# Weight streaming: each block load into the raw ring issued as two half-width DMAs, with the slot semaphore's completion counts rescaled

A Trainium2 kernel in raw Bass, reviewed for correctness before it was run.

## The reference

~~~python
import jax, jax.numpy as jnp
from jax import lax
import numpy as np
D_MODEL = 1024
BATCH = 1
SEQ = 256
DEPTH = 2
EPS = 1e-6
ROPE_THETA = 10000.0
N_BRANCH = 3
LRU_WIDTH = 512
LRU_BLOCKS = 8
LRU_BLOCK = LRU_WIDTH // LRU_BLOCKS
LRU_CONV = 4
LRU_C = 8.0
RET_HEADS = 8
RET_DK = 64
RET_DV = 64
RET_CHUNK = 128
MLA_HEADS = 8
MLA_Q_RANK = 384
MLA_KV_RANK = 256
MLA_NOPE = 64
MLA_ROPE = 32
MLA_V = 64
ATTN_BLOCK = 128
D_FF = 2816
FFN_CONV = 3
IN_SIZES = (LRU_WIDTH, LRU_WIDTH,
            RET_HEADS * RET_DK, RET_HEADS * RET_DK, RET_HEADS * RET_DV, RET_HEADS * RET_DV,
            MLA_Q_RANK, MLA_KV_RANK, MLA_ROPE,
            N_BRANCH * D_MODEL)
N_IN = (2 * LRU_WIDTH + 2 * RET_HEADS * RET_DK + 2 * RET_HEADS * RET_DV
        + MLA_Q_RANK + MLA_KV_RANK + MLA_ROPE + N_BRANCH * D_MODEL)
kernel_name = "hybrid_lru_retention_mla_convglu"
def rmsnorm(x, g):
    xf = x.astype(jnp.float32)
    y = xf * lax.rsqrt(jnp.mean(xf * xf, axis=-1, keepdims=True) + EPS)
    return (y * g.astype(jnp.float32)).astype(x.dtype)
def modulate(h, shift, scale):
    return h * (1.0 + scale[:, None, :]) + shift[:, None, :]
def causal_dwconv(x, w, b):
    k_w = w.shape[0]
    s = x.shape[1]
    xp = jnp.pad(x, ((0, 0), (k_w - 1, 0), (0, 0)))
    y = xp[:, k_w - 1:k_w - 1 + s] * w[k_w - 1] + b
    for k in range(k_w - 1):
        y = y + xp[:, k:k + s] * w[k]
    return y
def rope_tables(positions, dim):
    inv = ROPE_THETA ** (-jnp.arange(0, dim, 2, dtype=jnp.float32) / dim)
    ang = positions.astype(jnp.float32)[..., None] * inv
    return jnp.cos(ang), jnp.sin(ang)
def apply_rope(x, cos, sin):
    half = x.shape[-1] // 2
    x1, x2 = x[..., :half], x[..., half:]
    y = jnp.concatenate([x1 * cos - x2 * sin, x1 * sin + x2 * cos], axis=-1)
    return y.astype(x.dtype)
def split_cols(t):
    out = []
    start = 0
    for n in IN_SIZES:
        out.append(t[..., start:start + n])
        start += n
    return out
def rglru_branch(xb, gb, conv_w, conv_b, wa, ba, wx, bx, lam):
    bsz, s, _ = xb.shape
    xc = causal_dwconv(xb, conv_w, conv_b)
    xblk = xc.reshape(bsz, s, LRU_BLOCKS, LRU_BLOCK)
    r = jax.nn.sigmoid(jnp.einsum('bsnh,nhk->bsnk', xblk, wa).reshape(bsz, s, LRU_WIDTH) + ba)
    i = jax.nn.sigmoid(jnp.einsum('bsnh,nhk->bsnk', xblk, wx).reshape(bsz, s, LRU_WIDTH) + bx)
    log_a = -LRU_C * r.astype(jnp.float32) * jax.nn.softplus(-lam.astype(jnp.float32))
    a = jnp.exp(log_a)
    mult = jnp.sqrt(-jnp.expm1(2.0 * log_a))
    u = mult * (i * xc).astype(jnp.float32)
    def combine(p, q):
        a1, b1 = p
        a2, b2 = q
        return a1 * a2, a2 * b1 + b2
    _, h = lax.associative_scan(combine, (a, u), axis=1)
    return h.astype(xb.dtype) * jax.nn.gelu(gb)
def retention_branch(q, k, v, g, cos, sin):
    bsz, s, _ = q.shape
    nc = s // RET_CHUNK
    f32 = jnp.float32
    q = apply_rope(q.reshape(bsz, s, RET_HEADS, RET_DK), cos[:, :, None, :], sin[:, :, None, :]).astype(f32)
    k = apply_rope(k.reshape(bsz, s, RET_HEADS, RET_DK), cos[:, :, None, :], sin[:, :, None, :]).astype(f32)
    k = k * (RET_DK ** -0.5)
    v = v.reshape(bsz, s, RET_HEADS, RET_DV).astype(f32)
    log_gamma = jnp.log1p(-(2.0 ** (-5.0 - jnp.arange(RET_HEADS, dtype=f32))))
    idx = jnp.arange(RET_CHUNK, dtype=f32)
    diff = idx[:, None] - idx[None, :]
    causal = diff >= 0
    inner_decay = jnp.where(causal[None], jnp.exp(jnp.where(causal, diff, 0.0)[None] * log_gamma[:, None, None]), 0.0)
    kv_decay = jnp.exp((RET_CHUNK - 1.0 - idx)[None, :] * log_gamma[:, None])
    q_decay = jnp.exp((idx + 1.0)[:, None] * log_gamma[None, :])
    chunk_decay = jnp.exp(RET_CHUNK * log_gamma)
    qc = q.reshape(bsz, nc, RET_CHUNK, RET_HEADS, RET_DK)
    kc = k.reshape(bsz, nc, RET_CHUNK, RET_HEADS, RET_DK)
    vc = v.reshape(bsz, nc, RET_CHUNK, RET_HEADS, RET_DV)
    scores = jnp.einsum('bnchd,bnshd->bnhcs', qc, kc) * inner_decay
    y_inner = jnp.einsum('bnhcs,bnshe->bnche', scores, vc)
    kv = jnp.einsum('bnshd,bnshe,hs->nbhde', kc, vc, kv_decay)
    def step(state, kv_n):
        return state * chunk_decay[None, :, None, None] + kv_n, state
    _, s_prev = lax.scan(step, jnp.zeros((bsz, RET_HEADS, RET_DK, RET_DV), f32), kv)
    y_cross = jnp.einsum('bnchd,nbhde->bnche', qc, s_prev) * q_decay[None, None, :, :, None]
    y = (y_inner + y_cross).reshape(bsz, s, RET_HEADS, RET_DV)
    mu = jnp.mean(y, axis=-1, keepdims=True)
    var = jnp.mean(jnp.square(y - mu), axis=-1, keepdims=True)
    y = ((y - mu) * lax.rsqrt(var + EPS)).reshape(bsz, s, RET_HEADS * RET_DV).astype(g.dtype)
    return jax.nn.silu(g) * y
def mla_branch(cq, ckv, kr, q_norm_g, w_uq, kv_norm_g, w_ukv, cos, sin):
    bsz, s, _ = cq.shape
    dqk = MLA_NOPE + MLA_ROPE
    q = (rmsnorm(cq, q_norm_g) @ w_uq).reshape(bsz, s, MLA_HEADS, dqk)
    q_nope, q_rope = q[..., :MLA_NOPE], q[..., MLA_NOPE:]
    q_rope = apply_rope(q_rope, cos[:, :, None, :], sin[:, :, None, :])
    kvu = (rmsnorm(ckv, kv_norm_g) @ w_ukv).reshape(bsz, s, MLA_HEADS, MLA_NOPE + MLA_V)
    k_nope, v = kvu[..., :MLA_NOPE], kvu[..., MLA_NOPE:]
    k_rope = apply_rope(kr, cos, sin)
    q = jnp.concatenate([q_nope, q_rope], axis=-1)
    k = jnp.concatenate([k_nope, jnp.broadcast_to(k_rope[:, :, None, :], (bsz, s, MLA_HEADS, MLA_ROPE))], axis=-1)
    scale = dqk ** -0.5
    nb = s // ATTN_BLOCK
    qb = q.reshape(bsz, nb, ATTN_BLOCK, MLA_HEADS, dqk).transpose(1, 0, 2, 3, 4)
    key_idx = jnp.arange(s)
    def attend(args):
        q_blk, start = args
        sc = jnp.einsum('bqhd,bkhd->bhqk', q_blk, k).astype(jnp.float32) * scale
        q_idx = start + jnp.arange(ATTN_BLOCK)
        mask = key_idx[None, :] <= q_idx[:, None]
        sc = jnp.where(mask[None, None], sc, -1e30)
        p = jax.nn.softmax(sc, axis=-1).astype(v.dtype)
        return jnp.einsum('bhqk,bkhe->bqhe', p, v)
    o = lax.map(attend, (qb, jnp.arange(nb) * ATTN_BLOCK))
    return o.transpose(1, 0, 2, 3, 4).reshape(bsz, s, MLA_HEADS * MLA_V)
def mixer_sublayer(h, w_in, lru_conv_w, lru_conv_b, lru_wa, lru_ba, lru_wx, lru_bx, lru_lambda, lru_wo,
                   ret_wo, mla_q_norm_g, mla_w_uq, mla_kv_norm_g, mla_w_ukv, mla_wo, w_out,
                   cos_r, sin_r, cos_m, sin_m):
    bsz, s, _ = h.shape
    t = h @ w_in
    lru_x, lru_g, ret_q, ret_k, ret_v, ret_g, mla_cq, mla_ckv, mla_kr, gate_logits = split_cols(t)
    y_lru = rglru_branch(lru_x, lru_g, lru_conv_w, lru_conv_b, lru_wa, lru_ba, lru_wx, lru_bx, lru_lambda) @ lru_wo
    y_ret = retention_branch(ret_q, ret_k, ret_v, ret_g, cos_r, sin_r) @ ret_wo
    y_mla = mla_branch(mla_cq, mla_ckv, mla_kr, mla_q_norm_g, mla_w_uq, mla_kv_norm_g, mla_w_ukv, cos_m, sin_m) @ mla_wo
    gates = jax.nn.sigmoid(gate_logits).reshape(bsz, s, N_BRANCH, D_MODEL)
    merged = gates[:, :, 0] * y_lru + gates[:, :, 1] * y_ret + gates[:, :, 2] * y_mla
    return merged @ w_out
def conv_glu(h, w_up, conv_w, conv_b, w_down):
    up = causal_dwconv(h @ w_up, conv_w, conv_b)
    u, g = up[..., :D_FF], up[..., D_FF:]
    return (jax.nn.gelu(g) * u) @ w_down
def setup_inputs(seed: int = 0) -> dict:
    key = jax.random.key(seed)
    ks = jax.random.split(key, 32)
    f32 = jnp.float32
    L = DEPTH
    def dense(k, shape, fan_in, gain=1.0):
        return jax.random.normal(k, shape, f32) * (gain * fan_in ** -0.5)
    def gain(k, shape):
        return 1.0 + 0.05 * jax.random.normal(k, shape, f32)
    def bias(k, shape):
        return 0.02 * jax.random.normal(k, shape, f32)
    offs = jax.random.randint(ks[2], (BATCH, 1), 0, 4096, dtype=jnp.int32)
    positions = (offs + jnp.arange(SEQ, dtype=jnp.int32)[None, :]).astype(jnp.int32)
    a_c = jax.random.uniform(ks[12], (L, LRU_WIDTH), f32, minval=0.9, maxval=0.999)
    a_base = a_c ** (1.0 / LRU_C)
    lru_lambda = jnp.log(a_base) - jnp.log1p(-a_base)
    return {
        "x": jax.random.normal(ks[0], (BATCH, SEQ, D_MODEL), f32),
        "c": jax.random.normal(ks[1], (BATCH, D_MODEL), f32),
        "positions": positions,
        "ada_w": dense(ks[3], (L, D_MODEL, 6 * D_MODEL), D_MODEL, 0.5),
        "ada_b": bias(ks[4], (L, 6 * D_MODEL)),
        "mix_pre_g": gain(ks[5], (L, D_MODEL)),
        "mix_post_g": gain(ks[6], (L, D_MODEL)),
        "w_in": dense(ks[7], (L, D_MODEL, N_IN), D_MODEL),
        "lru_conv_w": dense(ks[8], (L, LRU_CONV, LRU_WIDTH), LRU_CONV),
        "lru_conv_b": bias(ks[9], (L, LRU_WIDTH)),
        "lru_wa": dense(ks[10], (L, LRU_BLOCKS, LRU_BLOCK, LRU_BLOCK), LRU_BLOCK),
        "lru_ba": bias(ks[11], (L, LRU_WIDTH)),
        "lru_wx": dense(ks[13], (L, LRU_BLOCKS, LRU_BLOCK, LRU_BLOCK), LRU_BLOCK),
        "lru_bx": bias(ks[14], (L, LRU_WIDTH)),
        "lru_lambda": lru_lambda,
        "lru_wo": dense(ks[15], (L, LRU_WIDTH, D_MODEL), LRU_WIDTH),
        "ret_wo": dense(ks[16], (L, RET_HEADS * RET_DV, D_MODEL), RET_HEADS * RET_DV),
        "mla_q_norm_g": gain(ks[17], (L, MLA_Q_RANK)),
        "mla_w_uq": dense(ks[18], (L, MLA_Q_RANK, MLA_HEADS * (MLA_NOPE + MLA_ROPE)), MLA_Q_RANK),
        "mla_kv_norm_g": gain(ks[19], (L, MLA_KV_RANK)),
        "mla_w_ukv": dense(ks[20], (L, MLA_KV_RANK, MLA_HEADS * (MLA_NOPE + MLA_V)), MLA_KV_RANK),
        "mla_wo": dense(ks[21], (L, MLA_HEADS * MLA_V, D_MODEL), MLA_HEADS * MLA_V),
        "w_out": dense(ks[22], (L, D_MODEL, D_MODEL), D_MODEL),
        "ffn_pre_g": gain(ks[23], (L, D_MODEL)),
        "ffn_post_g": gain(ks[24], (L, D_MODEL)),
        "ffn_w_up": dense(ks[25], (L, D_MODEL, 2 * D_FF), D_MODEL),
        "ffn_conv_w": dense(ks[26], (L, FFN_CONV, 2 * D_FF), FFN_CONV),
        "ffn_conv_b": bias(ks[27], (L, 2 * D_FF)),
        "ffn_w_down": dense(ks[28], (L, D_FF, D_MODEL), D_FF),
    }
def reference(x, c, positions, ada_w, ada_b, mix_pre_g, mix_post_g, w_in, lru_conv_w, lru_conv_b,
              lru_wa, lru_ba, lru_wx, lru_bx, lru_lambda, lru_wo, ret_wo, mla_q_norm_g, mla_w_uq,
              mla_kv_norm_g, mla_w_ukv, mla_wo, w_out, ffn_pre_g, ffn_post_g, ffn_w_up, ffn_conv_w,
              ffn_conv_b, ffn_w_down):
    cos_r, sin_r = rope_tables(positions, RET_DK)
    cos_m, sin_m = rope_tables(positions, MLA_ROPE)
    c_act = jax.nn.silu(c)
    for l in range(DEPTH):
        mod = c_act @ ada_w[l] + ada_b[l]
        sh_m, sc_m, g_m, sh_f, sc_f, g_f = jnp.split(mod, 6, axis=-1)
        h = modulate(rmsnorm(x, mix_pre_g[l]), sh_m, sc_m)
        y = mixer_sublayer(h, w_in[l], lru_conv_w[l], lru_conv_b[l], lru_wa[l], lru_ba[l], lru_wx[l],
                           lru_bx[l], lru_lambda[l], lru_wo[l], ret_wo[l], mla_q_norm_g[l], mla_w_uq[l],
                           mla_kv_norm_g[l], mla_w_ukv[l], mla_wo[l], w_out[l],
                           cos_r, sin_r, cos_m, sin_m)
        x = x + g_m[:, None, :] * rmsnorm(y, mix_post_g[l])
        h = modulate(rmsnorm(x, ffn_pre_g[l]), sh_f, sc_f)
        y = conv_glu(h, ffn_w_up[l], ffn_conv_w[l], ffn_conv_b[l], ffn_w_down[l])
        x = x + g_f[:, None, :] * rmsnorm(y, ffn_post_g[l])
    return x
_drawn_inputs = setup_inputs
def setup_inputs(seed=0):
    import zlib
    import numpy as np
    out = dict(_drawn_inputs(seed))
    spreads = {}
    factors = {'lru_conv_b': 76.712,
     'lru_ba': 200.0,
     'lru_bx': 200.0,
     'mla_q_norm_g': 8.0,
     'mla_kv_norm_g': 7.324,
     'ffn_post_g': 2.817,
     'ffn_conv_b': 5.142,
     'lru_wa': 31.56,
     'lru_lambda': 22.224,
     'lru_conv_w': 8.0,
     'lru_wx': 8.0,
     'lru_wo': 8.0}
    for name, (base, spread) in spreads.items():
        noise = np.random.default_rng([zlib.crc32(name.encode()), seed]).standard_normal(out[name].shape)
        drawn = base * np.exp(spread * noise) if base else spread * noise
        out[name] = __import__('jax').numpy.asarray(drawn.astype(out[name].dtype))
    for name, factor in factors.items():
        out[name] = (out[name] * factor).astype(out[name].dtype)
    return out
~~~

## The kernel before

This version passed the check below.

Parts that the change does not touch are left out, as marked.

~~~python
from contextlib import ExitStack
import numpy as np
import concourse.bass as bass
from concourse import mybir
P = 128
F32 = mybir.dt.float32
F32R = mybir.dt.float32r
I32 = mybir.dt.int32
ACT = mybir.ActivationFunctionType
ALU = mybir.AluOpType
AX_X = mybir.AxisListType.X
EPS = 1e-6
ROPE_THETA = 10000.0
LRU_C = 8.0
RING = 3
HEADS = 8
TINY = 2.0 ** -115
class Sig:
    def __init__(self, sem, per_layer):
        self.s = sem
        self.n = per_layer
    def at(self, l, k):
# ... lines 23 to 53 left out
VECTORS = [
# ... lines 55 to 60 left out
COL = {name: ch * P + sum(n for _, n in vecs[:i]) for ch, vecs in enumerate(VECTORS) for i, (name, _) in enumerate(vecs)}
NPAR = 2 * P + 56
def vectors(inputs):
    L = inputs["ada_b"].shape[0]
# ... lines 65 to 75 left out
BW = 256
# ... lines 77 to 109 left out
def weight_block(w, k0, k, c0, cols):
    block = np.asarray(w)[:, P * k0:P * (k0 + k), c0:c0 + cols]
    L = block.shape[0]
    return block.reshape(L, k, P, cols).transpose(0, 2, 1, 3).reshape(L, P, k * cols)
def weight_blocks(inputs):
    blocks = {}
    mixer = [weight_block(inputs[array], *where) for _, array, *where in mixer_plan()]
    blocks["mixer_blocks"] = np.concatenate(mixer, axis=2)
    up, down = inputs["ffn_w_up"], inputs["ffn_w_down"]
    blocks["up_blocks"] = np.stack([weight_block(up, 0, up.shape[1] // P, c0, BW) for c0 in range(0, up.shape[2], BW)], axis=1)
    blocks["down_blocks"] = np.stack([weight_block(down, k0, 2, 0, down.shape[2]) for k0 in range(0, down.shape[1] // P, 2)], axis=1)
    return blocks
def trunk_kernel(nc, A, consts, out):
    L, N_ADA, D = A["ada_rows"].shape
    T = A["x"].shape[1]
    DK = D // P
    TC = T // P
    FF = BW * A["down_blocks"].shape[1]
    NFF = FF // P
    W, QR, KVR, DQK = 512, 384, 256, 96
    WK = W // P
    QK, KVK = QR // P, KVR // P
    NCONST = consts.shape[1]
    assert (D, T, FF, W, QR, KVR, DQK) == (1024, 256, 2816, 512, 384, 256, 96)
    SCALE = DQK ** -0.5
    mixer_blocks = []
    J = {}
    width = 0
    for name, _, _, k, _, cols in mixer_plan():
        J[name] = len(mixer_blocks)
        mixer_blocks.append((width, k, cols))
        width += k * cols
    NM = len(mixer_blocks)
    PAIRS = NFF // 2
    NB = NM + 3 * PAIRS
# ... lines 145 to 149 left out
    END = NB - 5
    for j, like in ((END, 7), (END + 1, 6), (END + 2, 8), (END + 3, 7), (END + 4, 6)):
        SLOT[j] = SLOT[NB - 3 - like]
    assert SLOT[:RING] == list(range(RING)) and SLOT[-RING:] == [1, 2, 0]
    NTH = [SLOT[:j].count(SLOT[j]) for j in range(NB)]
    USES = [SLOT.count(s) for s in range(RING)]
    def previous(j):
        before = [b for b in range(j) if SLOT[b] == SLOT[j]]
        return before[-1] if before else max(b for b in range(NB) if SLOT[b] == (SLOT[j] + 1) % RING) - NB
    def at_slot(l, j):
        return (SLOT[j] + l) % RING
    ctx = ExitStack()
    with ctx:
        def sb(name, shape, dt=F32):
            return ctx.enter_context(nc.sbuf_tensor(name, shape, dt))
        def sem(name):
            return ctx.enter_context(nc.semaphore(name))
        def sig(name, per_layer):
            return Sig(sem(name), per_layer)
        PS = ctx.enter_context(nc.psum_tensor("banks", [P, 8, 512], F32))
        raw = sb("raw", [P, RING, 2048])
        w_hi = sb("w_hi", [P, RING, 2048], F32R)
        w_lo = sb("w_lo", [P, RING, 2048], F32R)
        x = sb("x", [P, TC, D])
        h32 = sb("h32", [P, DK, T])
        sb("space_a", [P, 1])
        h_hi = sb("h_hi", [P, DK, T], F32R)
        h_lo = sb("h_lo", [P, DK, T], F32R)
        sb("space_b", [P, 40])
        adw = sb("adw", [P, 2, D])
        cbc = sb("cbc", [P, D])
        ccol = sb("ccol", [P, 3, DK])
        mraw = sb("mraw", [P, 3 * DK])
        grow = sb("grow", [P, D])
        cst = sb("cst", [P, NCONST])
        cosr, sinr = sb("cosr", [P, T]), sb("sinr", [P, T])
        cosm, sinm = sb("cosm", [P, T]), sb("sinm", [P, T])
        par = sb("par", [P, L, NPAR])
        mod = sb("mod", [P, 24])
        hscale = sb("hscale", [P, DK])
        gcol = sb("gcol", [P, DK])
        st = sb("st", [P, 16])
        sums, part = sb("sums", [P, 2, TC, 2]), sb("part", [P, 2, TC])
        diag = sb("diag", [P, TC, P])
        lat_sd, lat_rc = sb("lat_sd", [P, 4]), sb("lat_rc", [P, 4])
        var_sd, var_rc = sb("var_sd", [P, 2, 8]), sb("var_rc", [P, 2, 8])
        smax, sneg = sb("smax", [P, TC, 2]), sb("sneg", [P, TC, 2])
        ssum, srec = sb("ssum", [P, TC, HEADS]), sb("srec", [P, TC, HEADS])
        spt = sb("spt", [P, 8, 2 * WK])
        vsum = sb("vsum", [P, 64])[:, 0:TC * HEADS].rearrange("p (c h) -> p c h", h=HEADS)
        AB = sb("AB", [P, 8, T])
        CD = sb("CD", [P, 8, T])
        EF = sb("EF", [P, 8, T])
        tmp = sb("tmp", [P, 5, T])
        lat = sb("lat", [P, 5, T])
        pbuf = sb("pbuf", [P, 2, 384])
        ptb = sb("ptb", [P, 2, 384])
        kr = sb("kr", [P, T])
        rot_tmp = pbuf[:].rearrange("p a b -> p (a b)")[:, 0:2 * T].rearrange("p (a b) -> p a b", a=2)
        rs2 = ptb[:, :, 0:T]
        decays = grow[:].rearrange("p (a b) -> p a b", b=T)
        o_home = [sb(n, [P, k * T + 64], F32R) for n, k in (("oa_hi", 4), ("oa_lo", 4), ("ob_hi", 5), ("ob_lo", 5))]
        def o_views(start):
            return [t[:, start:start + k * T].rearrange("p (k t) -> p k t", t=T) for t, k in zip(o_home, (4, 4, 5, 5))]
        oa_hi, oa_lo, ob_hi, ob_lo = o_views(8)
        la_hi, la_lo, lb_hi, lb_lo = o_views(0)
        wbd = sb("wbd", [P, 2, 4, P])
        pos_i = kr[:].bitcast(I32)
        def piece(i, n=P):
            return cst[:, i:i + n]
        NFIRST = 2 * P + 5
        ident, ones = piece(0), piece(P)
        inv_ret, inv_mla, eps, q_eps, tiny = (piece(2 * P + i, 1) for i in range(5))
        center, mean64, rot_r, rot_m = (piece(NFIRST + P * i) for i in range(4))
        c0 = NFIRST + 4 * P
        decay = cst[:, c0:c0 + HEADS * T].rearrange("p (h t) -> p h t", h=HEADS)
        mask = piece(c0 + HEADS * T, 3 * P)
        col = {**COL, "-8sp": P + 120, "8sp": P + 124}
        def PC(l, name, i=0, n=1):
            return par[:, l, col[name] + i:col[name] + i + n]
        raw_in = [sem(f"raw_in{s}") for s in range(RING)]
        hi_ready = sig("hi_ready", NB)
        lo_ready = sig("lo_ready", NB)
        blk_used = sig("blk_used", NB)
        NT = 3 * DK
        ADA0 = 2 * DK
        c_in, cst_in, pos_in, x_in, vec_in = (sem(n) for n in ("c_in", "cst_in", "pos_in", "x_in", "vec_in"))
        tables_in = sem("tables_in")
        ada_in = [sem(f"ada_in{i}") for i in range(ADA0 // 2 + 1)]
        cbc_ps, cbc_ev = sem("cbc_ps"), sem("cbc_ev")
        ada0_used, ada0_red, wbd_zero = sem("ada0_used"), sem("ada0_red"), sem("wbd_zero")
        mod0_evac, mod0_ready = sem("mod0_evac"), sem("mod0_ready")
        sig_c, c_ready, pro = sem("sig_c"), sem("c_ready"), sem("pro_dve")
        st_zero = sem("st_zero")
        ang_ready, trig_ready = sem("ang_ready"), sem("trig_ready")
        sp_a, sp_d = sem("sp_act"), sem("sp_dve")
        adw_in = [sem(f"adw_in{i}") for i in range(2)]
        ada_red = sig("ada_red", 2 * NT)
        tick, sp_tick = sem("pool_tick"), sem("sp_tick")
        mod_evac, mod_ready = sig("mod_evac", 2), sig("mod_ready", 2)
        gate_evac, gcol_ready = sig("gate_evac", 2), sig("gcol_ready", 2)
        x_ready = sig("x_ready", 8)
        n_ss, n_pt, n_sq, n_rs, n_dg = sig("n_ss", 8), sig("n_pt", 4), sig("n_sq", 4), sig("n_rs", 4), sig("n_dg", 4)
        n_tp, n_ha, n_hd, n_hi, n_lo = (sig(n, 8) for n in ("n_tp", "n_ha", "n_hd", "n_hi", "n_lo"))
        grow_ps, grow_ev = sig("grow_ps", 4), sig("grow_ev", 4)
        y_ps = sig("y_ps", 6)
        p_ss, p_pt, p_sq, p_rs, p_y = sig("p_ss", 8), sig("p_pt", 4), sig("p_sq", 4), sig("p_rs", 4), sig("p_y", 8)
        wbd_in = sig("wbd_in", 64)
        v_ps, v_ev = sig("v_ps", 1), sig("v_ev", 4)
        g_th, g_ev = sig("g_th", 2), sig("g_ev", 2)
        rot_ps, rot_t, rot_c, rope = sig("rot_ps", 4), sig("rot_t", 4), sig("rot_c", 4), sig("rope", 4)
        rs_ps, rs_p, rs_av = sig("rs_ps", 8), sig("rs_p", 8), sig("rs_av", 8)
        rv_sq, rv_ps, rv_sd, rv_rc, rv_x, rv_bc = (sig(n, 2) for n in ("rv_sq", "rv_ps", "rv_sd", "rv_rc", "rv_x", "rv_bc"))
        r_yn, r_o, r_ohi, r_olo = sig("r_yn", 2), sig("r_o", 2), sig("r_ohi", 2), sig("r_olo", 2)
        lx_c0, lx_c, lg_ev = sig("lx_c0", 2), sig("lx_c", 12), sig("lg_ev", 2)
        lr_ps, lr_ev = sig("lr_ps", 4), sig("lr_ev", 2)
        l_at, l_aa, l_v = sig("l_at", 2), sig("l_aa", 1), sig("l_v", 1)
        l_mult, l_ix, l_u, l_h, l_o = sig("l_mult", 1), sig("l_ix", 1), sig("l_u", 1), sig("l_h", 4), sig("l_o", 1)
        l_ohi, l_olo = sig("l_ohi", 1), sig("l_olo", 1)
        c_sq = sig("c_sq", 3)
        cq_hi, cq_lo, ckv_ev = sig("cq_hi", 2), sig("cq_lo", 2), sig("ckv_ev", 2)
        cs_ps, cs_sd, cs_rc, cs_bc = (sig(n, 1) for n in ("cs_ps", "cs_sd", "cs_rc", "cs_bc"))
        cn, cn_hi, cn_lo = sig("cn", 1), sig("cn_hi", 1), sig("cn_lo", 1)
        uq_ps, uq_ev = sig("uq_ps", 2), sig("uq_ev", 2)
        uk_ps, uk_ev = sig("uk_ps", 2), sig("uk_ev", 2)
        uv_ps, uv_ev = sig("uv_ps", 1), sig("uv_ev", 2)
        kt_ps, kt_t, kt_c, kt = (sig(n, 1) for n in ("kt_ps", "kt_t", "kt_c", "kt"))
        qt_ps, qt_t, qt_c, qt = (sig(n, 1) for n in ("qt_ps", "qt_t", "qt_c", "qt"))
        s_ps, s_m, s_max, s_neg = (sig(n, 4) for n in ("s_ps", "s_m", "s_max", "s_neg"))
        s_e, s_tp, s_tev, s_av = (sig(n, 4) for n in ("s_e", "s_tp", "s_tev", "s_av"))
        s_rc, s_n, m_tp = sig("s_rc", 1), sig("s_n", 2), sig("m_tp", 2)
        m_ohi, m_olo = sig("m_ohi", 2), sig("m_olo", 2)
        my_ps, mg_ps = sig("my_ps", 6), sig("mg_ps", 6)
        mg_th, mg_y, m_acc = sig("mg_th", 12), sig("mg_y", 12), sig("m_acc", 12)
        m_hi, m_lo = sig("m_hi", 4), sig("m_lo", 4)
        up_c0, up_c1, up_c = sig("up_c0", 2 * PAIRS), sig("up_c1", 2 * PAIRS), sig("up_c", 2 * PAIRS)
        f_gl, f_t, f_hi, f_lo = (sig(n, PAIRS) for n in ("f_gl", "f_t", "f_hi", "f_lo"))
        out_done = sem("out_done")
        def ada0_buf(t):
            def half(b, i):
                return b[:, 4 * i:4 * i + 4, :].rearrange("p a b -> p (a b)")
            return (raw[:, 1, 0:D], raw[:, 1, D:2 * D], raw[:, 2, 0:D], raw[:, 2, D:2 * D], half(EF, 0), half(EF, 1), half(AB, 0),
                    half(AB, 1), half(CD, 0), half(CD, 1), grow[:], half(h32, 1), adw[:, 0, :], adw[:, 1, :],
                    half(lat, 0), half(tmp, 0))[t]
        ON_PE = (0, 2, 8, 10)
        def ada0_landed(n):
            return (ada_in[n // 2], 32) if n < 14 else (ada_in[n - 7], 16)
        ACT_BANK, DVE_BANK = ((4, 5), (0, 1)), ((6, 7), (3, 2))
        def h_step(l, n, c, half):
            return 2 * half + c + 1 if l == 0 and n < 2 else 2 * n + half + 1
        def hidden_tile(i):
            hi, lo, n = (lb_hi, lb_lo, 0) if i is PAIRS - 1 else (la_hi, la_lo, 2) if i is PAIRS - 2 else (la_hi, la_lo, 0)
            return [t[:, n:n + 2, :].rearrange("p a b -> p (a b)") for t in (hi, lo)]
        def slot_in(l, j):
            return raw_in[at_slot(l, j)]
        def landed(l, j, more=0):
            earlier = sum(USES[(at_slot(l, j) - l0) % RING] for l0 in range(l))
            return slot_in(l, j), more + 16 * (earlier + NTH[j] + 1)
        def product_done(eng, l, j):
            eng.wait_ge(blk_used.s, blk_used.at(l, RING + j + 1))
        def y_bank(m):
            return (0, 7)[m % 2]
        def gate_bank(m):
            return 4 if m == 0 else (6, 5)[m % 2]
        def block_shape(t, l, j):
            _, k, cols = mixer_blocks[j]
            return t[:, at_slot(l, j), 0:k * cols].rearrange("p (k n) -> p k n", k=k)
        def load_mixer_block(queue, l, j):
            at, k, cols = mixer_blocks[j]
            return queue.dma_start(raw[:, at_slot(l, j), 0:k * cols], A["mixer_blocks"][l, :, at:at + k * cols])
        def kv_parts(t, l, j, packed):
            v = t[:, at_slot(l, j), :].bitcast(F32) if packed == "read" else t[:, at_slot(l, j), :]
            if packed:
                v = v.rearrange("p (k two h n) -> p k two h n", k=KVK, two=2, h=HEADS)
                return [v[:, :, i] for i in range(2)]
            v = v.rearrange("p (k h two n) -> p k h two n", k=KVK, two=2, h=HEADS)
            return [v[:, :, :, i] for i in range(2)]
        def uq_parts(t, l, j, packed):
            v = t[:, at_slot(l, j), 0:QK * 4 * DQK]
            if packed == "read":
                v = v.bitcast(F32)
            if packed:
                v = v.rearrange("p (k n) -> p k n", k=QK)
                nope = v[:, :, 0:2 * P].rearrange("p k (h n) -> p k h n", h=4)
                odd, even = (v[:, :, 2 * P + 64 * i:2 * P + 64 * i + 64].rearrange("p k (h n) -> p k h n", h=2) for i in range(2))
            else:
                v = v.rearrange("p (k h n) -> p k h n", k=QK, h=4)
                nope, odd, even = v[:, :, :, 0:64], v[:, :, 1:4:2, 64:DQK], v[:, :, 0:4:2, 64:DQK]
            return [nope, odd, even]
        def rope_rows(h):
            r = (64 if h % 2 == 0 else 0) + 32 * (h % 4 // 2)
            return slice(r, r + 32)
        def ffn_shape(t, slot, kind):
            k = 2 if kind == "down" else DK
            return t[:, slot, :].rearrange("p (k n) -> p k n", k=k)
        blk = ctx.enter_context(nc.Block())
        @blk.sync
        def _(sp):
            sp.dma_start(ccol[:, 0, :], A["c_cols"]).then_inc(c_in, 16)
            sp.dma_start(cst[:, 0:NFIRST], consts[:, 0:NFIRST]).then_inc(cst_in, 16)
            sp.dma_start(x[:], A["x"].rearrange("o (c p) d -> p (o c) d", p=P)).then_inc(x_in, 16)
            for n in range(ADA0):
                row = D * (n % 2) + P * (n // 2)
                src = A["ada_first"][ON_PE.index(n)] if n in ON_PE else A["ada_rows"][0, row:row + P, :]
                sp.dma_start(ada0_buf(n), src).then_inc(ada0_landed(n)[0], 16)
                if n == 3:
                    sp.dma_start(par[:, 0, 2 * P:], A["vectors"][:, 0, 2 * P:]).then_inc(vec_in, 16)
                if n == 7:
                    load_mixer_block(sp, 0, 0).then_inc(slot_in(0, 0), 16)
            for l in range(L):
                for j in range(NM):
                    if l == 0 and j == 0:
                        continue
                    if l > 0 or previous(j) >= 0:
                        sp.wait_ge(lo_ready.s, lo_ready.at(l, RING + previous(j) + 1))
                    if l == 0 and j in (1, 2):
                        sp.wait_ge(ada0_used, j)
                        sp.wait_ge(ada0_red, j)
                    sp.sem_inc(sp_tick, 1)
                    load_mixer_block(sp, l, j).then_inc(slot_in(l, j), 16)
                    if l == 0 and j == 2:
                        sp.dma_start(pos_i, A["positions"][0, :].partition_broadcast(P)).then_inc(pos_in, 16)
                        sp.dma_start(par[:, 0, 0:2 * P], A["vectors"][:, 0, 0:2 * P]).then_inc(vec_in, 16)
                        sp.dma_start(par[:, 1, :], A["vectors"][:, 1, :]).then_inc(vec_in, 16)
                    if j == 4:
                        sp.wait_ge(wbd_zero, 1)
                        for m, name in enumerate(("lru_wa", "lru_wx")):
                            for b in range(2):
                                blockw = A[name][bass.ds(l, 1)].rearrange("a (i b) h k -> (a b) h i k", b=2)[b]
                                sp.dma_start(wbd[64 * b:64 * b + 64, m, :, 64 * b:64 * b + 64], blockw).then_inc(wbd_in.s, 16)
                def load(j_wait, j, src):
                    sp.wait_ge(lo_ready.s, lo_ready.at(l, j_wait))
                    sp.sem_inc(sp_tick, 1)
                    sp.dma_start(raw[:, at_slot(l, j), :], src.rearrange("a p n -> p (a n)")).then_inc(slot_in(l, j), 16)
                def load_last(j, src):
                    load(RING + previous(j) + 1, j, src)
                def up(part, i):
                    return A["up_blocks"][l, bass.ds(i + PAIRS * (1 - part), 1)]
                def down(i):
                    return A["down_blocks"][l, bass.ds(i, 1)]
                load(NM + 1, NM, up(0, 0))
                load(NM + 2, NM + 1, up(1, 0))
                with sp.Fori(1, PAIRS - 2) as i:
                    load(3 * i + NM, NM + 2, up(0, i))
                    load(3 * i + NM + 1, NM + 3, up(1, i))
                    load(3 * i + NM + 2, NM + 4, down(i - 1))
                for j, i in ((END - 2, PAIRS - 2), (END, PAIRS - 1)):
                    load_last(j, up(0, i))
                    load_last(j + 1, up(1, i))
                for d in range(3):
                    load_last(END + 2 + d, down(PAIRS - 3 + d))
            out_v = out.rearrange("o (c p) d -> p (o c) d", p=P)
            for n in range(2 * TC):
                c, cols = n // 2, slice(512 * (n % 2), 512 * (n % 2) + 512)
                sp.wait_ge(x_ready.s, x_ready.at(L, n + 1))
                sp.dma_start(out_v[:, c, cols], x[:, c, cols]).then_inc(out_done, 16)
            sp.wait_ge(out_done, 32 * TC)
        @blk.gpsimd
        def _(pool):
            pool.sem_inc(lo_ready.s, RING)
            pool.sem_inc(blk_used.s, RING)
            nc.gpsimd.memset(wbd[:], 0.0).then_inc(wbd_zero, 1)
            ada_v = A["ada_rows"].rearrange("l (t p) d -> p (l t) d", p=P)
            TILES = 2 * NT * L - ADA0
            assert TILES % 2 == 0
            def load(n, slot):
                pool.dma_start(adw[:, slot, :], ada_v[:, bass.ds(n + ADA0, 1), :].rearrange("p a d -> p (a d)")).then_inc(adw_in[slot], 16)
            pool.wait_ge(ada0_red, ADA0 - len(ON_PE))
            pool.wait_ge(ada0_used, len(ON_PE))
            pool.wait_ge(hi_ready.s, hi_ready.at(0, 4))
            load(0, 0)
            load(1, 1)
            with pool.Fori(0, TILES // 2 - 1) as it:
                for slot in range(2):
                    pool.wait_ge(ada_red.s, it * 2 + (1 + slot))
                    pool.sem_inc(tick, 1)
                    load(it * 2 + (2 + slot), slot)
        @blk.scalar
        def _(act):
            A_ = nc.scalar.activation
            act.wait_ge(c_in, 16)
            A_(ccol[:, 1, :], ccol[:, 0, :], ACT.Sigmoid).then_inc(sig_c, 1)
            act.wait_ge(sig_c, 1)
            A_(pbuf[:, 1, 376:384], ccol[:, 1, :], ACT.Sqrt)
            for i in range(2):
                act.wait_ge(cbc_ps, i + 1)
                A_(cbc[:, 512 * i:512 * i + 512], PS[:, i, :], ACT.Copy).then_inc(cbc_ev, 1)
            act.wait_ge(x_in, 16)
            act.sem_inc(x_ready.s, 2 * TC)
            def sines(first):
                act.wait_ge(ang_ready, 1 + first // 2)
                for t in (sinr, cosr, sinm, cosm)[first:first + 2]:
                    A_(t[:], t[:], ACT.Sin).then_inc(trig_ready, 1)
            def softplus_exp():
                act.wait_ge(sp_d, 2)
                A_(spt[:, 2], spt[:, 1], ACT.Exp, scale=-1.0).then_inc(sp_a, 1)
            def softplus_log():
                act.wait_ge(sp_d, 3)
                A_(spt[:, 4], spt[:, 3], ACT.Ln).then_inc(sp_a, 1)
            def slot_free(l, j):
                if j == J[("gate", 2, 1)]:
                    act.wait_ge(mg_ps.s, mg_ps.at(l, 4))
                elif l > 0 or previous(j) >= 0:
                    act.wait_ge(blk_used.s, blk_used.at(l, RING + previous(j) + 1))
            def split_hi(l, j, dst, src):
                act.wait_ge(*landed(l, j))
                slot_free(l, j)
                A_(dst, src, ACT.Copy).then_inc(hi_ready.s, 1)
            def split_block(l, j):
                if j == J[("c", 2)]:
                    r = block_shape(raw, l, j)
                    d = w_hi[:, at_slot(l, j), :].rearrange("p (k n) -> p k n", k=DK)
                    act.wait_ge(*landed(l, j))
                    slot_free(l, j)
                    A_(d[:, :, 0:P], r[:, :, 0:P], ACT.Copy)
                    A_(d[:, :, P:2 * P].rearrange("p k (q n) -> p k q n", q=4),
                       r[:, :, P:P + 32].unsqueeze(2).to_broadcast([P, DK, 4, 32]), ACT.Copy).then_inc(hi_ready.s, 1)
                elif j == J[("ukv", 0)]:
                    act.wait_ge(*landed(l, j))
                    slot_free(l, j)
                    for d, r in zip(kv_parts(w_hi, l, j, True), kv_parts(raw, l, j, False)):
                        a = A_(d, r, ACT.Copy)
                    a.then_inc(hi_ready.s, 1)
                elif j in (J[("uq", 0)], J[("uq", 1)]):
                    act.wait_ge(*landed(l, j))
                    slot_free(l, j)
                    for d, r in zip(uq_parts(w_hi, l, j, True), uq_parts(raw, l, j, False)):
                        a = A_(d, r, ACT.Copy)
                    a.then_inc(hi_ready.s, 1)
                elif j < NM:
                    split_hi(l, j, block_shape(w_hi, l, j), block_shape(raw, l, j))
                else:
                    split_hi(l, j, w_hi[:, at_slot(l, j), :], raw[:, at_slot(l, j), :])
            def square(l, n, c, half):
                cols = slice(512 * half, 512 * half + 512)
                first = l == 0 and n < 2
                junk = ((pbuf, ptb) if first else (lat, tmp))[c][:].rearrange("p a b -> p (a b)")[:, 0:512] if first else                     (lat, tmp)[c][:].rearrange("p a b -> p (a b)")[:, cols]
                act.wait_ge(x_ready.s, x_ready.at(l, 2 * n + half + 1))
                A_(junk, x[:, c, cols], ACT.Square, accum_out=sums[:, 0, c, half:half + 1]).then_inc(n_ss.s, 1)
                act.wait_ge(n_ss.s, n_ss.at(l, 2 * n + half + 1))
                if half == 0:
                    A_(part[:, 0, c:c + 1], sums[:, 0, c, 0:1], ACT.Identity, scale=1.0 / D, bias=eps).then_inc(n_pt.s, 1)
                else:
                    act.wait_ge(n_pt.s, n_pt.at(l, n + 1))
                    A_(st[:, 2 + c:3 + c], sums[:, 0, c, 1:2], ACT.Sqrt, scale=1.0 / D, bias=part[:, 0, c:c + 1]).then_inc(n_sq.s, 1)
            def modulate(l, n, c, half):
                cs = slice(P * c, P * c + P)
                act.wait_ge(n_tp.s, n_tp.at(l, 2 * n + half + 1))
                for i in range(2):
                    k = 4 * half + i
                    a = A_(h32[:, k, cs], PS[:, ACT_BANK[c][half], P * i:P * i + P], ACT.Identity,
                           scale=hscale[:, k:k + 1], bias=mod[:, k:k + 1])
                a.then_inc(n_ha.s, 1)
            def h_high(l, n, c, half):
                cs, ks = slice(P * c, P * c + P), slice(4 * half, 4 * half + 4)
                act.wait_ge(n_ha.s, n_ha.at(l, h_step(l, n, c, half)))
                act.wait_ge(n_hd.s, n_hd.at(l, h_step(l, n, c, half)))
                A_(h_hi[:, ks, cs], h32[:, ks, cs], ACT.Copy).then_inc(n_hi.s, 1)
            def post_square(l, ph, c, half):
                n = 2 * ph + c
                if (c, half) == (1, 1):
                    product_done(act, l, NM - 1 if ph == 0 else NB - 1)
                else:
                    act.wait_ge(y_ps.s, y_ps.at(l, 3 * ph + 2 * c + half + 1))
                junk = (CD, AB)[c][:].rearrange("p a b -> p (a b)")[:, 512 * half:512 * half + 512]
                A_(junk, PS[:, 2 * c + half, :], ACT.Square, accum_out=sums[:, 1, c, half:half + 1]).then_inc(p_ss.s, 1)
                act.wait_ge(p_ss.s, p_ss.at(l, 2 * n + half + 1))
                if half == 0:
                    A_(part[:, 1, c:c + 1], sums[:, 1, c, 0:1], ACT.Identity, scale=1.0 / D, bias=eps).then_inc(p_pt.s, 1)
                else:
                    act.wait_ge(p_pt.s, p_pt.at(l, n + 1))
                    A_(st[:, 8 + c:9 + c], sums[:, 1, c, 1:2], ACT.Sqrt, scale=1.0 / D,
                       bias=part[:, 1, c:c + 1]).then_inc(p_sq.s, 1)
            def half_end(l, ph, first):
                post_square(l, ph, 0, 0)
                post_square(l, ph, 0, 1)
                if l == L - 1 and ph == 1:
                    post_square(l, ph, 1, 0)
                    post_square(l, ph, 1, 1)
                    return
                l2, n = (l, 2) if ph == 0 else (l + 1, 0)
                square(l2, n, 0, 0)
                square(l2, n, 0, 1)
                post_square(l, ph, 1, 0)
                post_square(l, ph, 1, 1)
                act.wait_ge(mod_ready.s, mod_ready.at(l, ph + 2))
                if ph == 0:
                    modulate(l2, n, 0, 0)
                    square(l2, n + 1, 1, 0)
# ... lines 539 to 577 left out
            for l in range(L):
# ... lines 579 to 595 left out
                def lru_gates(i):
# ... lines 597 to 602 left out
                    a.then_inc(lr_ev.s, 1)
                def gained(dst, src, name, i):
                    return A_(dst, src, ACT.Copy, scale=PC(l, name, i))
                product_done(act, l, J[("c", 0)])
                for i in range(2):
# ... lines 608 to 625 left out
                for t in range(4):
                    a = A_(decays[:, t, :], h32[:, 4 + t, :], ACT.Exp, scale=PC(l, "-8sp", t))
                a.then_inc(l_at.s, 1)
                for t in range(4):
                    a = A_(h32[:, 4 + t, :], h32[:, 4 + t, :], ACT.Tanh, scale=PC(l, "8sp", t))
                a.then_inc(l_at.s, 1)
                act.wait_ge(l_at.s, l_at.at(l, 1))
# ... lines 633 to 769 left out
                def ffn_split(i, part):
                    slot = at_slot(l, NM + 2 + part)
                    j = i * 3 + (NM + 2 + part)
                    act.wait_ge(*landed(l, NM + 2 + part, i * 16))
                    act.wait_ge(blk_used.s, blk_used.at(l, j + 1))
                    A_(w_hi[:, slot, :], raw[:, slot, :], ACT.Copy).then_inc(hi_ready.s, 1)
                conv(0, 0, 0, first=True)
                split_block(l, NM + 3)
# ... lines 778 to 818 left out
        def _(dve):
            V = nc.vector
# ... lines 821 to 827 left out
            PI = 3.1415925
            TWO_PI = 6.283185307179586
            PARTS = (6.28125, 2029 / 2 ** 20)
            REST = TWO_PI - PARTS[0] - PARTS[1]
            MAGIC = 12582912.0
# ... lines 833 to 842 left out
            def softplus(stage):
# ... lines 844 to 858 left out
                else:
                    dve.wait_ge(sp_a, 2)
                    step(V.tensor_tensor(spt[:, 6], spt[:, 6], spt[:, 4], ALU.add))
                    for l0 in range(L):
                        for name, sign in (("-8sp", -LRU_C), ("8sp", LRU_C)):
                            ins = V.tensor_scalar(par[:, l0, col[name]:col[name] + WK], spt[:, 6, WK * l0:WK * l0 + WK], sign,
                                                  None, ALU.mult)
# ... lines 866 to 881 left out
            def split_block(l, j):
                if j == J[("c", 2)]:
                    r = block_shape(raw, l, j)
                    h = w_hi[:, at_slot(l, j), :].bitcast(F32).rearrange("p (k n) -> p k n", k=DK)
                    d = w_lo[:, at_slot(l, j), :].rearrange("p (k n) -> p k n", k=DK)
                    dve.wait_ge(hi_ready.s, hi_ready.at(l, j + 1))
                    V.tensor_tensor(d[:, :, 0:P], r[:, :, 0:P], h[:, :, 0:P], ALU.subtract)
# ... lines 889 to 892 left out
                elif j == J[("ukv", 0)]:
                    dve.wait_ge(hi_ready.s, hi_ready.at(l, j + 1))
                    for d, r, h in zip(kv_parts(w_lo, l, j, True), kv_parts(raw, l, j, False), kv_parts(w_hi, l, j, "read")):
                        v = V.tensor_tensor(d, r, h, ALU.subtract)
                    v.then_inc(lo_ready.s, 1)
                elif j in (J[("uq", 0)], J[("uq", 1)]):
                    dve.wait_ge(hi_ready.s, hi_ready.at(l, j + 1))
                    for d, r, h in zip(uq_parts(w_lo, l, j, True), uq_parts(raw, l, j, False), uq_parts(w_hi, l, j, "read")):
                        v = V.tensor_tensor(d, r, h, ALU.subtract)
                    v.then_inc(lo_ready.s, 1)
                elif j < NM:
                    _, k, cols = mixer_blocks[j]
                    n = k * cols
                    s = at_slot(l, j)
                    split_lo(l, j, w_lo[:, s, 0:n], raw[:, s, 0:n], w_hi[:, s, 0:n].bitcast(F32))
                else:
                    s = at_slot(l, j)
                    split_lo(l, j, w_lo[:, s, :], raw[:, s, :], w_hi[:, s, :].bitcast(F32))
            def inverse_rms(l, n, c):
                dve.wait_ge(n_sq.s, n_sq.at(l, n + 1))
# ... lines 913 to 1051 left out
            for l in range(L):
# ... lines 1053 to 1333 left out
                def ffn_split(i, part):
                    slot = at_slot(l, NM + 2 + part)
                    dve.wait_ge(hi_ready.s, hi_ready.at(l, i * 3 + (NM + 3 + part)))
                    V.tensor_tensor(w_lo[:, slot, :], raw[:, slot, :], w_hi[:, slot, :].bitcast(F32), ALU.subtract).then_inc(lo_ready.s, 1)
                conv(0, 0, 0, first=True)
                split_block(l, NM + 3)
# ... lines 1340 to 1391 left out
        def _(pe):
            MM = nc.tensor.matmul
# ... lines 1394 to 1425 left out
            def two_tiles(l, j, bank):
                ready(l, j)
                if j == J[("c", 2)]:
                    wh, wl = (t[:, at_slot(l, j), :].rearrange("p (k n) -> p k n", k=DK) for t in (w_hi, w_lo))
                else:
                    wh, wl = weights(l, j)
# ... lines 1432 to 1457 left out
            for l in range(L):
# ... lines 1459 to 1589 left out
                ready(l, j)
                wh, wl = (t[:, at_slot(l, j), :].rearrange("p (k two n) -> p k two n", k=KVK, two=2) for t in (w_hi, w_lo))
                def uk(i):
                    pe.wait_ge(uq_ev.s, uq_ev.at(l, i + 1))
# ... lines 1594 to 1782 left out
                gate_rows(l, 1, 1, 7)
                s_g, s_u, s_d = (at_slot(l, NM + 2 + part) for part in range(3))
                up_proj(0, 0, at_slot(l, NM), RING + NM + 1, True)
                up_proj(1, 1, at_slot(l, NM + 1), RING + NM + 2)
                def up_pair(i):
                    pe.wait_ge(up_c.s, up_c.at(l, i * 2 - 1))
# ... lines 1789 to 1804 left out
                def last_down(d, c):
                    down_proj(PAIRS - 3 + d, at_slot(l, END + 2 + d), RING + END + 3 + d, False, d == 2, c)
                last_down(0, 0)
                last_down(1, 0)
# ... lines 1809 to 1816 left out
_INS = ["x", "positions", "lru_wa", "lru_wx"]
def kernel(**inputs):
# ... lines 1819 to 1822 left out
    for name in _INS:
        a = np.ascontiguousarray(inputs[name])
        arrays[f"in_{name}"] = a
        aps[name] = nc.dram_tensor(f"in_{name}", a.shape, mybir.dt.from_np(a.dtype), kind="ExternalInput").ap()
    for name, a in (("ada_rows", np.ascontiguousarray(np.swapaxes(inputs["ada_w"], 1, 2))), ("vectors", vectors(inputs)),
                    ("ada_first", first_rows(inputs["ada_w"])), *weight_blocks(inputs).items(), ("c_cols", np.ascontiguousarray(inputs["c"].reshape(-1, P).T))):
        arrays[f"in_{name}"] = a
        aps[name] = nc.dram_tensor(f"in_{name}", a.shape, mybir.dt.from_np(a.dtype), kind="ExternalInput").ap()
# ... lines 1831 to 1833 left out
    consts = nc.dram_tensor("shape_constants", table.shape, F32, kind="ExternalInput").ap()
    out = nc.dram_tensor("out", shape, F32, kind="ExternalOutput").ap()
# ... lines 1836 to 1839 left out
~~~

## The change

Every weight block going into the three-slot `raw` ring is now fetched by two DMAs of half the columns each, for both the mixer blocks and the feed-forward blocks. Both halves add 16 to the semaphore of their slot, so a landed block is worth 32, and `landed` scales its target to match. The splits into `w_hi` and `w_lo`, the slot rotation and the slot-release waits stay as they were.

~~~diff
--- before.py
+++ after.py
@@ -303,9 +303,9 @@
         def slot_in(l, j):
             return raw_in[at_slot(l, j)]
         def landed(l, j, more=0):
             earlier = sum(USES[(at_slot(l, j) - l0) % RING] for l0 in range(l))
-            return slot_in(l, j), more + 16 * (earlier + NTH[j] + 1)
+            return slot_in(l, j), more + 32 * (earlier + NTH[j] + 1)
         def product_done(eng, l, j):
             eng.wait_ge(blk_used.s, blk_used.at(l, RING + j + 1))
         def y_bank(m):
             return (0, 7)[m % 2]
@@ -315,9 +315,12 @@
             _, k, cols = mixer_blocks[j]
             return t[:, at_slot(l, j), 0:k * cols].rearrange("p (k n) -> p k n", k=k)
         def load_mixer_block(queue, l, j):
             at, k, cols = mixer_blocks[j]
-            return queue.dma_start(raw[:, at_slot(l, j), 0:k * cols], A["mixer_blocks"][l, :, at:at + k * cols])
+            half = k * cols // 2
+            for i in (0, half):
+                queue.dma_start(raw[:, at_slot(l, j), i:i + half],
+                                A["mixer_blocks"][l, :, at + i:at + i + half]).then_inc(slot_in(l, j), 16)
         def kv_parts(t, l, j, packed):
             v = t[:, at_slot(l, j), :].bitcast(F32) if packed == "read" else t[:, at_slot(l, j), :]
             if packed:
                 v = v.rearrange("p (k two h n) -> p k two h n", k=KVK, two=2, h=HEADS)
@@ -354,9 +357,9 @@
                 sp.dma_start(ada0_buf(n), src).then_inc(ada0_landed(n)[0], 16)
                 if n == 3:
                     sp.dma_start(par[:, 0, 2 * P:], A["vectors"][:, 0, 2 * P:]).then_inc(vec_in, 16)
                 if n == 7:
-                    load_mixer_block(sp, 0, 0).then_inc(slot_in(0, 0), 16)
+                    load_mixer_block(sp, 0, 0)
             for l in range(L):
                 for j in range(NM):
                     if l == 0 and j == 0:
                         continue
@@ -365,9 +368,9 @@
                     if l == 0 and j in (1, 2):
                         sp.wait_ge(ada0_used, j)
                         sp.wait_ge(ada0_red, j)
                     sp.sem_inc(sp_tick, 1)
-                    load_mixer_block(sp, l, j).then_inc(slot_in(l, j), 16)
+                    load_mixer_block(sp, l, j)
                     if l == 0 and j == 2:
                         sp.dma_start(pos_i, A["positions"][0, :].partition_broadcast(P)).then_inc(pos_in, 16)
                         sp.dma_start(par[:, 0, 0:2 * P], A["vectors"][:, 0, 0:2 * P]).then_inc(vec_in, 16)
                         sp.dma_start(par[:, 1, :], A["vectors"][:, 1, :]).then_inc(vec_in, 16)
@@ -379,9 +382,11 @@
                                 sp.dma_start(wbd[64 * b:64 * b + 64, m, :, 64 * b:64 * b + 64], blockw).then_inc(wbd_in.s, 16)
                 def load(j_wait, j, src):
                     sp.wait_ge(lo_ready.s, lo_ready.at(l, j_wait))
                     sp.sem_inc(sp_tick, 1)
-                    sp.dma_start(raw[:, at_slot(l, j), :], src.rearrange("a p n -> p (a n)")).then_inc(slot_in(l, j), 16)
+                    src = src.rearrange("a p n -> p (a n)")
+                    for i in (0, D):
+                        sp.dma_start(raw[:, at_slot(l, j), i:i + D], src[:, i:i + D]).then_inc(slot_in(l, j), 16)
                 def load_last(j, src):
                     load(RING + previous(j) + 1, j, src)
                 def up(part, i):
                     return A["up_blocks"][l, bass.ds(i + PAIRS * (1 - part), 1)]
~~~

## The check

The check is the build for the chip, then a run in the instruction-level simulator with its race detector on. The run must end, and the outputs must be finite and agree with the reference within bounds. The ways it can end:

A. it passes
B. a data race: two accesses to the same memory (SBUF, PSUM or DRAM) that nothing orders, a PSUM bank conflict among them
C. a semaphore race: a wait that different increments can meet, or an increment or clear that is not ordered with a wait and can change what the wait sees
D. deadlock or hang: instructions wait on each other for ever, whether the build finds the cycle, the simulator stops, or the run times out
E. NaN or inf turns up in an output or on the way
F. wrong values: finite, but they differ from the reference by more than the check allows
G. a read of memory that was never written or still holds another tile's data, or an access out of bounds
H. the build refuses the kernel: no space, an operand or instruction that the hardware rules do not allow, or a check of the builder such as low-precision accumulation
I. the chip stops the program with an error

## The review, before the run

**Shapes and coverage.** The feed-forward halves are columns 0:1024 and 1024:2048 of a 2048-wide slot (8·256 for up, 2·1024 for down), so `i:i + D` covers the block exactly. A mixer block is cut at `k * cols // 2`. Even the irregular ones have an even width, for example `uq` at 3·384 = 1152, cut at 576. Source and destination offsets match. Safe.

**Slot reuse.** Both halves are issued after one `sp.wait_ge(lo_ready.s, ...)` for the slot's previous block. The low split of that block follows its high split, so both readers of `raw` are done. The first use of slots 1 and 2 still waits on `ada0_used` and `ada0_red`. Safe.

**Issue sites.** Both callers of `load_mixer_block` drop their own `.then_inc`, so nothing is counted twice. The `load` closure also gives 2·16 per block. Increments are 32 per block everywhere.

**Static waits.** `landed(l, j)` with `more=0` asks for 32·(earlier + NTH[j] + 1). Two halves may be in flight on one semaphore, but the target is the full sum, so both must finish. This is the pattern `ada0_landed` already uses with 32. The mixer, the blocks before the loop and the tail blocks after it are safe.

**Waits inside the feed-forward loop.** `ffn_split` on the scalar engine has its own trip term: `act.wait_ge(*landed(l, NM + 2 + part, i * 16))`. The base is now in units of 32, but this term still advances by 16 per trip. Each trip puts one block in each slot, so the semaphore advances by 32.

Let B = 32·(earlier + NTH + 1), the value once the first looped block of a slot has landed:

- i = 0: target B, needed B. Correct.
- i = 1: the semaphore already holds B, and two half loads bring it to B+32. The target is B+16 and the needed value is B+32. Either half can meet the wait, or a mixture of engine completions from both.
- i = 2: the previous block has already brought the semaphore to B+32, and the target is B+32. The wait passes with nothing of the new block landed. Later trips fall further behind.

PAIRS is 11 and the SP loop runs i = 1..8, so indices past 1 are reached.

**Whether anything else orders the read.** The other wait in `ffn_split`, on `blk_used` at `j + 1`, says only that the product of block j−3 is done. The load is issued after `lo_ready` of block j−3, and no line ties its completion to that product. `A_(w_hi[:, slot, :], raw[:, slot, :], ACT.Copy)` reads all 2048 columns while the second half may still be arriving. The vector engine's `ffn_split` waits only on `hi_ready`, so it inherits the gap.

Issuing both halves from SP does not help. The Trainium skill's DMA page says completion is not FIFO per issuing engine, and that two in-flight DMAs sharing a semaphore can fill a count between them.

**Which report comes first.** The first bad point is the wait at i = 1 in layer 0. It is a partial wait on a semaphore with two unordered increments outstanding, so different increments can satisfy it. That is visible at the wait, before the copy touches `raw`. If the detector treats DMAs of one queue as ordered, the first report is instead the copy against the second half's write, a data race. Wrong values would follow only if neither were reported.

**Other risks.** No deadlock: the short waits ask for less than arrives, and the static ones ask for exactly the sum. No new memory, PSUM bank or arithmetic is involved.

The place that deserves the least trust is the `i * 16` in the scalar engine's `ffn_split`.

A 3%, B 41%, C 50%, D 1%, E 1%, F 2%, G 1%, H 1%, I 0%.

Forecast: C.

## The result

The version failed with a semaphore race.

~~~text
SemaphoreRace: Activation (I-1148) waits for semaphore $102 raw_in2 >= 496, which can be met by SP (I-265) (incremented it to 496) and also by SP (I-270) (incremented it to 512): on hardware the wait may pass after either.
~~~

## The repair

A later version passed the same check. Against the failing version:

~~~diff
--- before.py
+++ after.py
@@ -769,19 +769,19 @@
                 def gelu(i):
                     act.wait_ge(up_c.s, up_c.at(l, i * 2 + 1))
                     A_(flat2(EF, 0), flat2(EF, 0), ACT.Gelu_apprx_tanh).then_inc(f_gl.s, 1)
                 def hidden_hi(i):
                     act.wait_ge(f_t.s, f_t.at(l, i + 1))
                     A_(hidden_tile(i)[0], flat2(tmp, 0), ACT.Copy).then_inc(f_hi.s, 1)
                 def ffn_split(i, part):
                     slot = at_slot(l, NM + 2 + part)
                     j = i * 3 + (NM + 2 + part)
-                    act.wait_ge(*landed(l, NM + 2 + part, i * 16))
+                    act.wait_ge(*landed(l, NM + 2 + part, i * 32))
                     act.wait_ge(blk_used.s, blk_used.at(l, j + 1))
                     A_(w_hi[:, slot, :], raw[:, slot, :], ACT.Copy).then_inc(hi_ready.s, 1)
                 conv(0, 0, 0, first=True)
                 split_block(l, NM + 3)
                 gelu(0)
                 conv(1, 1, 0, first=True)
                 split_block(l, NM + 4)
                 hidden_hi(0)
                 with act.Fori(1, PAIRS - 3) as i:
~~~

## Why

**The fault.** The change makes every block load add 32 to its slot's semaphore: two DMAs, each with `.then_inc(slot_in(l, j), 16)`. `landed` was rescaled in its static part, `more + 32 * (earlier + NTH[j] + 1)`. The `more` term comes from the caller, and one visible caller computes it in the old unit. The scalar engine's `ffn_split` still said `act.wait_ge(*landed(l, NM + 2 + part, i * 16))`. The static part counts blocks at 32 each, while the trip term counts them at 16 each.

**The loads.** In the feed-forward loop each SP trip loads one block into each of the three slots, so each `raw_in` semaphore rises by 32 per trip. Let B be the value once block `NM + 2 + part` has landed; B is a multiple of 32. Block `i` of that slot is complete at B + 32i, and the wait asked for B + 16i. For every odd `i` that is an odd multiple of 16, a value that falls partway through the pair of increments of some block.

**The message.** Every increment of `raw_in2` is 16, and increments come in pairs, one pair per block. 496 is 31·16, so it is the value after the first half of the 16th block loaded into that slot. 512 is 32·16, the value after the second half of the same block. These are the two increments the tool names, "incremented it to 496" and "incremented it to 512". No static wait can produce 496, because 496 is not a multiple of 32. The message therefore points to a wait whose trip term is an odd multiple of 16, which is `ffn_split` with odd `i`.

If `i` is 1, then B is 480, or 15 blocks, and the wait needed 512. Both halves are issued back to back and may be in flight together. On hardware a count of 496 may then come from either half, which is the tool's complaint.

**Even trips.** At `i` = 2 the target is B + 32, the full count of the block before the one needed. Such a wait is too early, and the copy out of `raw` could run before its block arrived. The check stopped before showing this: not run.

**The repair.** It has one changed line, `i * 16` to `i * 32`. The target becomes B + 32i, the sum of all increments up to and including both halves of the block about to be read.

Nothing beyond that sum can be in flight. The next load into the slot is issued only after `sp.wait_ge(lo_ready.s, lo_ready.at(l, j_wait))`, and the low split of the present block comes after its high split. Only the last increment can therefore complete the count. This is a cure: the copy now waits for all of its data, and the later version passed with both half loads kept.

Splitting the loads and sharing one semaphore between the halves was not itself at fault. The static waits already asked for the full sum and were not changed.

**What is not settled.** The slot table and the mixer plan are partly left out, as is the body of the scalar loop that calls `ffn_split`. So the layer, the `part` and the exact trip of I-1148 are not counted out here; the number in the message shows that `i` is odd.

## On a chip

Yes, by the code and the Trainium skill's DMA page, though no run on a chip is shown. Each participating DMA engine adds to the semaphore separately, and two DMAs in flight on one semaphore can fill a count between them, so the wait may pass while parts of the block are missing. From trip 2 the target is a whole block or more behind, so the scalar engine could copy stale weights into `w_hi` with no error raised.

## The review in hindsight

The review found the fault and its letter. The deciding step was refusing to stop at the rescaled `landed` and following its `more` argument to the caller. "The base is now in units of 32, but this term still advances by 16 per trip." Its worked case, target B+16 against a needed B+32 with either half able to meet the wait, has the form of the tool's 496 and 512. It also weighed the data race that would follow, and chose the semaphore race because the ambiguity shows at the wait, before the copy.

One step is brief but right. "the SP loop runs i = 1..8, so indices past 1 are reached" goes from SP's trip variable to the index of `ffn_split` without saying that the two differ by one: SP trip 1 loads block `NM + 2`, which is index 0 in `ffn_split`. The conclusion holds, since SP's trip 8 loads what `ffn_split` calls index 7.

## What to carry to other kernels

When one transfer is split into several that share a semaphore, the unit of that semaphore changes, and every number in the old unit must change with it. Look past the helper that computes the target to the offsets its callers pass in, above all those multiplied by a loop index, since they may agree on trip 0 and drift afterwards. For a wait on the full sum of all halves, check also that the next load on that semaphore cannot be issued before the data is consumed. A target that falls between the unordered increments of two transfers in flight is a race.
